# Expert phase of the MoE step: gather order on the Pool queue and prefetch for the overflow-block loop

A Trainium2 kernel in raw Bass, reviewed for correctness before it was run.

## The reference

~~~python
import jax, jax.numpy as jnp
from jax import lax
import numpy as np
D_MODEL = 1024
BATCH = 1
SEQ = 1024
DEPTH = 1
DEC_BATCH = 8
DEC_SEQ = 4
PAST_LEN = 8192
PAGE_SIZE = 128
BRANCH_WIDTH = D_MODEL // 2
N_BRANCHES = 3
CONV_A_WIDTH = 31
CONV_A_GROUPS = 8
SGU_CHUNK = 128
SGU_HEADS = 8
CONV_C_WIDTH = 3
N_GROUPS = 4
EXPERTS_PER_GROUP = 8
N_EXPERTS = N_GROUPS * EXPERTS_PER_GROUP
TOP_K = 2
D_FF_EXPERT = D_MODEL // 2
MOE_BLOCK = 128
IN_COLS = 7 * BRANCH_WIDTH + N_BRANCHES * D_MODEL
EPS = 1e-6
kernel_name = "hybrid_conv_sgu_shortconv_hmoe_step"
def rms_norm(x, g):
    xf = x.astype(jnp.float32)
    y = xf * lax.rsqrt(jnp.mean(xf * xf, axis=-1, keepdims=True) + EPS)
    return (y * g.astype(jnp.float32)).astype(x.dtype)
def layer_norm(x, g, b, n_groups=1):
    shp = x.shape
    xf = x.astype(jnp.float32).reshape(shp[:-1] + (n_groups, shp[-1] // n_groups))
    mu = jnp.mean(xf, axis=-1, keepdims=True)
    xc = xf - mu
    var = jnp.mean(xc * xc, axis=-1, keepdims=True)
    y = (xc * lax.rsqrt(var + EPS)).reshape(shp)
    return (y * g.astype(jnp.float32) + b.astype(jnp.float32)).astype(x.dtype)
def causal_dwconv(x, hist, w):
    k = w.shape[0]
    xp = jnp.concatenate([hist.astype(x.dtype), x], axis=1)
    y = lax.conv_general_dilated(xp, w[:, None, :].astype(x.dtype), window_strides=(1,),
                                 padding='VALID', dimension_numbers=('NWC', 'WIO', 'NWC'),
                                 feature_group_count=x.shape[-1])
    return y, xp[:, -(k - 1):]
def chunk_spatial_mix(v, w_s, b_s):
    n, t, c = v.shape
    n_chunks = -(-t // SGU_CHUNK)
    pad = n_chunks * SGU_CHUNK - t
    vp = jnp.pad(v, ((0, 0), (0, pad), (0, 0))).reshape(n, n_chunks, SGU_CHUNK, SGU_HEADS, c // SGU_HEADS)
    mask = jnp.tril(jnp.ones((SGU_CHUNK, SGU_CHUNK), dtype=bool))
    w = jnp.where(mask[None], w_s, 0).astype(v.dtype)
    s = jnp.einsum('hts,bnshd->bnthd', w, vp) + b_s.T.astype(v.dtype)[None, None, :, :, None]
    return s.reshape(n, n_chunks * SGU_CHUNK, c)[:, :t]
def hier_moe(h, w_rg, b_rg, w_re, b_re, w1, w3, w2):
    t, d = h.shape
    hf = h.astype(jnp.float32)
    tok = jnp.arange(t, dtype=jnp.int32)
    g_logits = hf @ w_rg.astype(jnp.float32) + b_rg.astype(jnp.float32)
    g_prob = jax.nn.softmax(g_logits, axis=-1)
    g_sel = jnp.argmax(g_logits, axis=-1).astype(jnp.int32)
    e_logits = (hf @ w_re.astype(jnp.float32) + b_re.astype(jnp.float32)).reshape(t, N_GROUPS, EXPERTS_PER_GROUP)
    e_in = e_logits[tok, g_sel]
    top_v, top_i = lax.top_k(e_in, TOP_K)
    gate = jax.nn.softmax(top_v, axis=-1) * g_prob[tok, g_sel][:, None]
    expert = g_sel[:, None] * EXPERTS_PER_GROUP + top_i.astype(jnp.int32)
    a = t * TOP_K
    e_flat = expert.reshape(a)
    tok_flat = jnp.repeat(tok, TOP_K)
    order = jnp.argsort(e_flat)
    e_sorted = e_flat[order]
    tok_sorted = tok_flat[order]
    w_sorted = gate.reshape(a)[order]
    counts = jnp.zeros((N_EXPERTS,), jnp.int32).at[e_flat].add(1)
    starts = jnp.cumsum(counts) - counts
    padded = (counts + MOE_BLOCK - 1) // MOE_BLOCK * MOE_BLOCK
    pends = jnp.cumsum(padded)
    pstarts = pends - padded
    dest = pstarts[e_sorted] + (jnp.arange(a, dtype=jnp.int32) - starts[e_sorted])
    n_blocks = -(-a // MOE_BLOCK) + N_EXPERTS
    rows = jnp.zeros((n_blocks * MOE_BLOCK, d), h.dtype).at[dest].set(h[tok_sorted])
    block_e = jnp.minimum(jnp.searchsorted(pends, jnp.arange(n_blocks, dtype=jnp.int32) * MOE_BLOCK,
                                           side='right'), N_EXPERTS - 1)
    def expert_block(args):
        xb, e = args
        return (jax.nn.silu(xb @ w1[e]) * (xb @ w3[e])) @ w2[e]
    y_rows = lax.map(expert_block, (rows.reshape(n_blocks, MOE_BLOCK, d), block_e)).reshape(n_blocks * MOE_BLOCK, d)
    contrib = y_rows[dest] * w_sorted[:, None].astype(y_rows.dtype)
    return jnp.zeros((t, d), y_rows.dtype).at[tok_sorted].add(contrib)
def trunk_layer(x, c, hist_a, hist_c, norm1_g, norm2_g, w_ada, b_ada, w_in, a_dw_w, a_dw_b,
                a_norm_g, a_norm_b, b_norm_g, b_norm_b, b_spatial_w, b_spatial_b, c_conv_w,
                w_branch, w_out, w_router_g, b_router_g, w_router_e, b_router_e, w1, w3, w2):
    n, t, d = x.shape
    wd = BRANCH_WIDTH
    mod = (jax.nn.silu(c) @ w_ada + b_ada)[:, None, :]
    sh1, sc1, g1, sh2, sc2, g2 = jnp.split(mod, 6, axis=-1)
    h = rms_norm(x, norm1_g) * (1 + sc1) + sh1
    z = h @ w_in
    a_val, a_gt, b_u, b_v, c_b, c_c, c_h, gates = jnp.split(z, [wd * i for i in range(1, 8)], axis=-1)
    a = a_val * jax.nn.sigmoid(a_gt)
    a, new_hist_a = causal_dwconv(a, hist_a, a_dw_w)
    a = jax.nn.silu(layer_norm(a + a_dw_b, a_norm_g, a_norm_b, CONV_A_GROUPS))
    u = jax.nn.gelu(b_u)
    v = layer_norm(jax.nn.gelu(b_v), b_norm_g, b_norm_b)
    bb = u * chunk_spatial_mix(v, b_spatial_w, b_spatial_b)
    ch, new_hist_c = causal_dwconv(c_c * c_h, hist_c, c_conv_w)
    cc = c_b * ch
    br = jnp.einsum('ntgc,gcd->ntgd', jnp.stack([a, bb, cc], axis=2), w_branch)
    gsig = jax.nn.sigmoid(gates.reshape(n, t, N_BRANCHES, d))
    mixed = jnp.sum(gsig * br, axis=2) @ w_out
    x = x + g1 * mixed
    h2 = rms_norm(x, norm2_g) * (1 + sc2) + sh2
    y = hier_moe(h2.reshape(n * t, d), w_router_g, b_router_g, w_router_e, b_router_e, w1, w3, w2)
    x = x + g2 * y.reshape(n, t, d).astype(x.dtype)
    return x, new_hist_a, new_hist_c, v
def setup_inputs(seed: int = 0) -> dict:
    key = jax.random.key(seed)
    k = jax.random.split(key, 30)
    L, D, W, E, F = DEPTH, D_MODEL, BRANCH_WIDTH, N_EXPERTS, D_FF_EXPERT
    f32 = jnp.float32
    def nrm(i, shape, s):
        return jax.random.normal(k[i], shape, f32) * s
    return {
        "x_prompt": nrm(0, (BATCH, SEQ, D), 1.0),
        "x_sample": nrm(1, (DEC_BATCH, DEC_SEQ, D), 1.0),
        "c_prompt": nrm(2, (BATCH, D), 1.0),
        "c_sample": nrm(3, (DEC_BATCH, D), 1.0),
        "state_conv_a": nrm(4, (L, DEC_BATCH, CONV_A_WIDTH - 1, W), 0.5),
        "state_conv_c": nrm(5, (L, DEC_BATCH, CONV_C_WIDTH - 1, W), 1.0),
        "norm1_g": 1.0 + nrm(6, (L, D), 0.02),
        "norm2_g": 1.0 + nrm(7, (L, D), 0.02),
        "w_ada": nrm(8, (L, D, 6 * D), 0.3 * D ** -0.5),
        "b_ada": nrm(9, (L, 6 * D), 0.02),
        "w_in": nrm(10, (L, D, IN_COLS), D ** -0.5),
        "a_dw_w": nrm(11, (L, CONV_A_WIDTH, W), CONV_A_WIDTH ** -0.5),
        "a_dw_b": nrm(12, (L, W), 0.02),
        "a_norm_g": 1.0 + nrm(13, (L, W), 0.02),
        "a_norm_b": nrm(14, (L, W), 0.02),
        "b_norm_g": 1.0 + nrm(15, (L, W), 0.02),
        "b_norm_b": nrm(16, (L, W), 0.02),
        "b_spatial_w": nrm(17, (L, SGU_HEADS, SGU_CHUNK, SGU_CHUNK), SGU_CHUNK ** -0.5),
        "b_spatial_b": 1.0 + nrm(18, (L, SGU_HEADS, SGU_CHUNK), 0.02),
        "c_conv_w": nrm(19, (L, CONV_C_WIDTH, W), CONV_C_WIDTH ** -0.5),
        "w_branch": nrm(20, (L, N_BRANCHES, W, D), W ** -0.5),
        "w_out": nrm(21, (L, D, D), D ** -0.5),
        "w_router_g": nrm(22, (L, D, N_GROUPS), D ** -0.5),
        "b_router_g": nrm(23, (L, N_GROUPS), 0.01),
        "w_router_e": nrm(24, (L, D, E), D ** -0.5),
        "b_router_e": nrm(25, (L, E), 0.01),
        "w1": nrm(26, (L, E, D, F), D ** -0.5),
        "w3": nrm(27, (L, E, D, F), D ** -0.5),
        "w2": nrm(28, (L, E, F, D), F ** -0.5),
        "final_norm_g": 1.0 + nrm(29, (D,), 0.02),
    }
def reference(x_prompt, x_sample, c_prompt, c_sample, state_conv_a, state_conv_c,
              norm1_g, norm2_g, w_ada, b_ada, w_in, a_dw_w, a_dw_b, a_norm_g, a_norm_b,
              b_norm_g, b_norm_b, b_spatial_w, b_spatial_b, c_conv_w, w_branch, w_out,
              w_router_g, b_router_g, w_router_e, b_router_e, w1, w3, w2, final_norm_g):
    xp, xs = x_prompt, x_sample
    pa, pc, sa, sc, sv = [], [], [], [], []
    for l in range(DEPTH):
        lp = [p[l] for p in (norm1_g, norm2_g, w_ada, b_ada, w_in, a_dw_w, a_dw_b, a_norm_g, a_norm_b,
                             b_norm_g, b_norm_b, b_spatial_w, b_spatial_b, c_conv_w, w_branch, w_out,
                             w_router_g, b_router_g, w_router_e, b_router_e, w1, w3, w2)]
        hza = jnp.zeros((xp.shape[0], CONV_A_WIDTH - 1, BRANCH_WIDTH), xp.dtype)
        hzc = jnp.zeros((xp.shape[0], CONV_C_WIDTH - 1, BRANCH_WIDTH), xp.dtype)
        xp, ha, hc, _ = trunk_layer(xp, c_prompt, hza, hzc, *lp)
        pa.append(ha)
        pc.append(hc)
        xs, ha_s, hc_s, v_s = trunk_layer(xs, c_sample, state_conv_a[l], state_conv_c[l], *lp)
        sa.append(ha_s)
        sc.append(hc_s)
        sv.append(v_s)
    y_prompt = rms_norm(xp, final_norm_g)
    y_sample = rms_norm(xs, final_norm_g)
    new_conv_a_prompt = jnp.stack(pa)
    new_conv_c_prompt = jnp.stack(pc)
    new_conv_a_sample = jnp.stack(sa)
    new_conv_c_sample = jnp.stack(sc)
    new_sgu_v_sample = jnp.stack(sv)
    return (y_prompt, y_sample, new_conv_a_prompt, new_conv_c_prompt, new_conv_a_sample, new_conv_c_sample, new_sgu_v_sample)
_drawn_inputs = setup_inputs
def setup_inputs(seed=0):
    import zlib
    import numpy as np
    out = dict(_drawn_inputs(seed))
    spreads = {}
    factors = {'norm2_g': 6.913,
     'a_dw_b': 8.0,
     'a_norm_g': 8.0,
     'a_norm_b': 8.0,
     'b_norm_g': 2.907,
     'b_norm_b': 2.8,
     'b_spatial_b': 8.0,
     'b_router_g': 8.0,
     'b_router_e': 8.0,
     'final_norm_g': 2.92}
    for name, (base, spread) in spreads.items():
        noise = np.random.default_rng([zlib.crc32(name.encode()), seed]).standard_normal(out[name].shape)
        drawn = base * np.exp(spread * noise) if base else spread * noise
        out[name] = __import__('jax').numpy.asarray(drawn.astype(out[name].dtype))
    for name, factor in factors.items():
        out[name] = (out[name] * factor).astype(out[name].dtype)
    return out
~~~

## The kernel before

This version passed the check below.

Parts that the change does not touch are left out, as marked.

~~~python
import numpy as np
import concourse.bass as bass
from concourse import mybir
from contextlib import ExitStack
F32 = mybir.dt.float32
F32R = mybir.dt.float32r
BF16 = mybir.dt.bfloat16
I32 = mybir.dt.int32
U32 = mybir.dt.uint32
ALU = mybir.AluOpType
ACT = mybir.ActivationFunctionType
AX = mybir.AxisListType
P = 128
D = 1024
KD = D // P
W = D // 2
CW = W // P
SEQ, NS, TS = 1024, 8, 4
SMP = NS * TS
HALF = SEQ // 2
PT = HALF // P
TOK = SEQ + SMP
NT = 2 * PT + 1
KA, KC = 31, 3
HA, HC = KA - 1, KC - 1
HEADS = 8
NE, NG, EG, FF = 32, 4, 8, 512
NR = NG + NE
KF = FF // P
EPS = 1e-6
NB_A, NB_C, NB_B = 0, 2, 1
GELU0 = 1.5957691216057308
GELU1 = GELU0 * 0.044715
MAGIC = 0x5F375A86
BIG = 3.0e38
TPAD = 2048
NBLK = 9
OOB = 4 * TPAD - 1
MAXX = 16
# ... lines 40 to 44 left out
NI = O0 + KD
NSPLIT = O0
AS, CS = HA + TS, HC + TS
NPAR = KA + KC + 3 + NS * HC
PAR_B, PAR_G, PAR_S, PAR_H = KA + KC, KA + KC + 1, KA + KC + 2, KA + KC + 3
N_PAR = 25
N_RT = 12
N_CONST = 17
COL = dict(a_val=0, a_gt=W, b_u=2 * W, b_v=3 * W, c_b=4 * W, c_c=5 * W, c_h=6 * W, gates=7 * W)
def build(nc, x_prompt, x_sample, c_prompt, c_sample, state_conv_a, state_conv_c, norm1_g, norm2_g,
# ... lines 55 to 59 left out
    with ctx:
        def sem(name):
            return ctx.enter_context(nc.semaphore(name))
        mod_dram = nc.dram_tensor("mod_rows", (9, 6 * D), F32, kind="Internal").ap()
        h2_dram = nc.dram_tensor("h2_rows", (TOK, D), F32, kind="Internal").ap()
        x1_dram = nc.dram_tensor("x1_rows", (TOK, D), F32, kind="Internal").ap()
        y_dram = nc.dram_tensor("y_rows", (2 * TPAD, D), F32, kind="Internal").ap()
        table = nc.dram_tensor("slot_table", (NBLK * P * NE, 1), I32, kind="Internal").ap()
        table_rows = table.rearrange("(r e) o -> r (e o)", e=NE)
        base = (nc.sbuf_base + 31) // 32 * 32
        top = [base]
# ... lines 71 to 77 left out
        TG = [HALF, HALF + SMP]
        TM = TG[1]
# ... lines 80 to 210 left out
        scol = [sb(f"scol{s}", [P, 1], I32) for s in range(2)]
        xcol = sb("xcol", [P, 1], I32)
        xtok = sb("xtok", [P, 1], I32)
        cnt = sb("cnt", [NE, 1])
# ... lines 215 to 225 left out
        z = [ctx.enter_context(nc.psum_tensor(f"z{s}", [P, 2, 512], F32)) for s in range(2)]
        q = [ctx.enter_context(nc.psum_tensor(f"q{s}", [P, 2, 512], F32)) for s in range(2)]
# ... lines 228 to 266 left out
        def chunk(t, i):
            return t[:, i, :] if isinstance(i, int) else \
                t[:, bass.ds(i, 1), :].rearrange("p o t -> p (o t)")
        def zparts(s, g):
            return [(z[s][:, 0, 0:HALF], 0, HALF)] if g == 0 else \
# ... lines 272 to 324 left out
            for n in range(2, KD):
                use(n % 2, "oT", g, n)
        for i in range(PT + 1):
            use(0, "h2T", 1, i), use(1, "lg", 1, i)
        use(0, "rank"), use(1, "cnt"), use(1, "pos"), use(1, "list")
        def q_wait_free(pe, *name, more=0):
            s, n = QUSE[name]
            if n:
                pe.wait_ge(q_free[s], n + more)
            return s
        def q_wait_ready(eng, *name, more=0):
            s, n = QFILL[name]
            eng.wait_ge(q_ready[s], n + 1 + more)
            return s
        def q_wait_read(eng, *name, more=0):
            s, n = QUSE[name]
            eng.wait_ge(q_free[s], n + 1 + more)
        def before_wait(eng, n):
            n = n if isinstance(n, int) else eng.to_reg(n)
            eng.wait_ge(c_in, 32)
            return n
        def tiles(g):
            return [(t, P) for t in range(PT)] + ([(PT, SMP)] if g else [])
        def x_rows(g, t):
            return x_sample.rearrange("n t d -> (n t) d") if t == PT else \
                x_prompt[0, (g * PT + t) * P:(g * PT + t + 1) * P, :]
        XT = [(g, t, rows) for g in range(2) for t, rows in tiles(g)]
        XN = {(g, t): n for n, (g, t, _) in enumerate(XT)}
        XUSE = {(g, t): sum(1 for gg, tt, _ in XT[:n] if tt % 2 == t % 2) for n, (g, t, _) in enumerate(XT)}
        rt_const, tab_out = sem("rt_const"), sem("tab_out")
        rt_m = sem("rt_m")
        rt_e = sem("rt_e")
        oh_ok, wk_ok = sem("oh_ok"), sem("wk_ok")
        dst_ok, tab_sc = sem("dst_ok"), sem("tab_sc")
        tb_in, tok_ok = sem("tb_in"), sem("tok_ok")
        row_ok, xls_ok, xrow_ok = sem("row_ok"), sem("xls_ok"), sem("xrow_ok")
        xg0_ok, gcol_ok, scol_ok = sem("xg0_ok"), sem("gcol_ok"), sem("scol_ok")
        m_w13, m_w2, m_xg, m_sc = ([sem(f"{n}{s}") for s in range(2)] for n in ("m_w13", "m_w2", "m_xg", "m_sc"))
        m_T, m_xT, m_H, m_sg, m_g, m_G, m_gT, m_Y, m_y = (
            sem(n) for n in ("m_T", "m_xT", "m_H", "m_sg", "m_g", "m_G", "m_gT", "m_Y", "m_y"))
        o_w, o_c, o_x, o_sc = (sem(n) for n in ("o_w", "o_c", "o_x", "o_sc"))
        f_in = [sem(f"f_in{s}") for s in range(2)]
        f_par, f_a, f_sum, f_sq, f_y = (sem(n) for n in ("f_par", "f_a", "f_sum", "f_sq", "f_y"))
        f_out = [sem(f"f_out{s}") for s in range(2)]
        def dense_done(eng):
            eng.wait_ge(item_mm, 2 * NI)
            eng.wait_ge(h2_out, 16 * NT)
            eng.wait_ge(x1_out, 16 * NT)
            eng.wait_ge(x1_sq, NT)
            q_wait_read(eng, "lg", 1, PT)
        def expert_rows(w, e):
            return w[0, bass.ds(e, 1)].rearrange("o (p k) f -> p (o k) f", p=P)
        def moe_sync(sp):
            def load13(e, s):
                for j, w in enumerate((w1, w3)):
                    sp.dma_start(w13[s][:, j], expert_rows(w, e)).then_inc(m_w13[s], 16)
            def load2(e, s):
                sp.dma_start(w2s[s][:], expert_rows(w2, e)).then_inc(m_w2[s], 16)
            sp.wait_ge(item_mm, item_no(1, O0 // 2, 0))
            load13(0, 0)
            dense_done(sp)
            load2(0, 0)
            load13(1, 1)
            load2(1, 1)
            with sp.Fori(0, NE // 2 - 1) as r:
                for s in range(2):
                    sp.wait_ge(m_H, r * 2 + (s + 1))
                    load13(r * 2 + (s + 2), s)
                    sp.wait_ge(m_Y, r * 2 + (s + 1))
                    load2(r * 2 + (s + 2), s)
            sp.wait_ge(xrow_ok, 1)
            sp.wait_ge(m_Y, NE)
            n = sp.value_load(xrow[0:1, 0, MAXX:MAXX + 1], min_val=0, max_val=MAXX)
            with sp.If(n > 0):
                with sp.Fori(0, n) as i:
                    e = sp.value_load(xrow[0:1, 1, bass.ds(i, 1)], min_val=0, max_val=NE - 1)
                    b = sp.value_load(xrow[0:1, 2, bass.ds(i, 1)], min_val=1, max_val=NBLK - 1)
                    for j, w in enumerate((w1, w3)):
                        sp.dma_start(w13[0][:, j], expert_rows(w, e)).then_inc(o_w, 16)
                    sp.dma_start(w2s[0][:], expert_rows(w2, e)).then_inc(o_w, 16)
                    sp.dma_start(xcol[:], table[bass.ds(b * (P * NE), P * NE), :].rearrange(
                        "(r e) o -> r e o", e=NE)[:, bass.ds(e, 1), :].rearrange("r e o -> r (e o)"), allow_slow_non_contiguous=True).then_inc(o_w, 16)
                    n_ = before_wait(sp, i * 16 + 16)
                    sp.wait_ge(o_sc, n_)
            for s in range(2):
                sp.wait_ge(m_sc[s], 16 * (NE // 2))
            def final_load(r, s, rows):
                r0 = r * (2 * P) + s * P
                sp.dma_start(x1a[0:rows, s, :], x1_dram[bass.ds(r0, rows), :]).then_inc(f_in[s], 16)
                for k in range(2):
                    sp.dma_start(yin[0:rows, s, k, :], y_dram[bass.ds(r0 + k * TPAD, rows), :]).then_inc(f_in[s], 16)
            final_load(0, 0, P)
            final_load(0, 1, P)
            with sp.Fori(1, PT) as r:
                for s in range(2):
                    sp.wait_ge(f_sum, r * 2 + (s - 1))
                    final_load(r, s, P)
            sp.wait_ge(f_sum, NT - 2)
            final_load(PT, 0, SMP)
        def moe_gpsimd(pool):
            dense_done(pool)
            pool.memset(xg[0][:], 0.0).then_inc(xg0_ok, 1)
            pool.drain()
            pool.memset(xg[1][:], 0.0).then_inc(xg0_ok, 1)
            pool.wait_ge(dst_ok, 1)
            pool.wait_ge(tab_out, 16)
            for t in range(NT):
                rows = P if t < NT - 1 else SMP
                for k in range(2):
                    pool.indirect_dma_start(table, bass.IndirectOffsetOnAxis(ap=dsti[0:rows, k, t:t + 1], axis=0),
                                            vali[0:rows, k, t:t + 1], None, bounds_check=NBLK * P * NE - 1,
                                            oob_is_err=False).then_inc(tab_sc, 16)
            pool.wait_ge(tab_sc, 16 * 2 * NT)
            pool.dma_start(tb0[:], table_rows[0:P, :]).then_inc(tb_in, 16)
            pool.wait_ge(tok_ok, 1)
            def gather_dma(s, col, done):
                pool.indirect_dma_start(xg[s][:], None, h2_dram, bass.IndirectOffsetOnAxis(ap=col[:, 0:1], axis=0),
                                        bounds_check=TOK - 1, oob_is_err=False).then_inc(done, 16)
            def scatter_dma(s, col, done):
                pool.indirect_dma_start(y_dram, bass.IndirectOffsetOnAxis(ap=col[:, 0:1], axis=0), ysb[s][:], None,
                                        bounds_check=2 * TPAD - 1, oob_is_err=False).then_inc(done, 16)
            def gather(e, s):
                if first(e) >= 2:
                    pool.wait_ge(m_T, e - 1)
                pool.tensor_copy(gcol[s][:], tok0[:, bass.ds(e, 1)]).then_inc(gcol_ok, 1)
                n_ = before_wait(pool, e + 1)
                pool.wait_ge(gcol_ok, n_)
                gather_dma(s, gcol[s], m_xg[s])
            def scatter(e, s, r):
                if first(r):
                    pool.wait_ge(m_sc[s], r * 16)
                pool.tensor_copy(scol[s][:], tb0[:, bass.ds(e, 1)]).then_inc(scol_ok, 1)
                n_ = before_wait(pool, e + 1)
                pool.wait_ge(scol_ok, n_)
                pool.wait_ge(m_y, e + 1)
                scatter_dma(s, scol[s], m_sc[s])
            pool.wait_ge(xg0_ok, 2)
            for s in range(2):
                gather(s, s)
            for s in range(2):
                gather(s + 2, s)
                scatter(s, s, 0)
            with pool.Fori(1, NE // 2 - 1) as r:
                for s in range(2):
                    gather(r * 2 + (s + 2), s)
                    scatter(r * 2 + s, s, r)
            for s in range(2):
                scatter(NE - 2 + s, s, NE // 2 - 1)
            pool.wait_ge(xrow_ok, 1)
            for s in range(2):
                pool.wait_ge(m_sc[s], 16 * (NE // 2))
            n = pool.value_load(xrow[0:1, 0, MAXX:MAXX + 1], min_val=0, max_val=MAXX)
            with pool.If(n > 0):
                with pool.Fori(0, n) as i:
                    n_ = before_wait(pool, i + 1)
                    pool.wait_ge(o_c, n_)
                    gather_dma(0, xtok, o_x)
                    n_ = before_wait(pool, i + (NE + 1))
                    pool.wait_ge(m_y, n_)
                    scatter_dma(0, xcol, o_sc)
            def final_store(r, s, rows, dst):
                pool.wait_ge(f_y, r * 2 + (s + 1))
                pool.dma_start(dst, yacc[0:rows, s, :]).then_inc(f_out[s], 16)
            with pool.Fori(0, PT) as r:
                for s in range(2):
                    final_store(r, s, P, y_prompt[0, bass.ds(r * (2 * P) + s * P, P), :])
            final_store(PT, 0, SMP, y_sample.rearrange("n t d -> (n t) d"))
            pool.wait_ge(f_out[0], 16 * (PT + 1))
            pool.wait_ge(f_out[1], 16 * PT)
            pool.wait_ge(st_out, 16 * (3 + 2 * NS))
        def step_T(pe, e, s):
            if first(e):
                pe.wait_ge(m_xT, e)
            for k in range(KD):
                last = pe.transpose(q[0][:, k // 4, (k % 4) * P:(k % 4 + 1) * P],
                                    xg[s][:, :].rearrange("p (c k) -> p k c", k=KD)[:, k, :], ident[:])
            last.then_inc(m_T, 1)
        def step_H(pe, e, s):
            pe.wait_ge(m_xT, e + 1)
            if first(e):
                pe.wait_ge(m_g, e)
            for k in range(KD):
                for j in range(2):
                    last = pe.matmul(z[0][:, j, :], xT[s][:, k, :], w13[s][:, j, k, :], start=(k == 0), stop=(k == KD - 1))
            last.then_inc(m_H, 1)
        def step_G(pe, e):
            pe.wait_ge(m_g, e + 1)
# ... lines 512 to 516 left out
        def step_Y(pe, e, s):
# ... lines 518 to 520 left out
            for k in range(KF):
                for j in range(2):
                    last = pe.matmul(z[1][:, j, :], gT[:, k, :], w2s[s][:, k, j * 512:(j + 1) * 512],
                                     start=(k == 0), stop=(k == KF - 1))
            last.then_inc(m_Y, 1)
        def moe_tensor(pe):
            s = q_wait_free(pe, "rank")
            pe.wait_ge(oh_ok, 1)
            pe.wait_ge(rt_const, N_RT)
            for t in range(NT):
                out = q[s][:, 0, t * NE:(t + 1) * NE]
                for j in range(t):
                    pe.matmul(out, oneb[:], ohs[:, j, :], start=(j == 0), stop=False)
                last = pe.matmul(out, tri[:], ohs[:, t, :], start=(t == 0), stop=True)
            last.then_inc(q_ready[s], 1)
            s = q_wait_free(pe, "cnt")
# ... lines 537 to 540 left out
            pe.wait_ge(row_ok, 1)
            pe.matmul(q[s][0:NE, 0, 0:1], trif[:], rowc[:], start=True, stop=True).then_inc(q_ready[s], 1)
            s = q_wait_free(pe, "list")
            pe.wait_ge(xls_ok, 1)
            pe.matmul(q[s][0:1, 0, 0:MAXX + 1], onef[:, 0:1], xls[:], start=True, stop=True).then_inc(q_ready[s], 1)
            q_wait_read(pe, "rank")
            q_wait_read(pe, "list")
            for s in range(2):
                pe.wait_ge(z_free[s], NI)
            def T(r, s):
                pe.wait_ge(m_xg[s], r * 16 + 16)
                step_T(pe, r * 2 + s, s)
            def H(r, s):
                pe.wait_ge(m_w13[s], r * 32 + 32)
                step_H(pe, r * 2 + s, s)
            def Y(r, s):
                pe.wait_ge(m_w2[s], r * 16 + 16)
                step_Y(pe, r * 2 + s, s)
            T(0, 0)
            H(0, 0)
            T(0, 1)
            step_G(pe, 0)
            H(0, 1)
            T(1, 0)
            Y(0, 0)
            step_G(pe, 1)
            with pe.Fori(1, NE // 2) as r:
                H(r, 0)
                T(r, 1)
                Y(r - 1, 1)
                step_G(pe, r * 2)
                H(r, 1)
                with pe.If(r < NE // 2 - 1):
                    T(r + 1, 0)
                Y(r, 0)
                step_G(pe, r * 2 + 1)
            Y(NE // 2 - 1, 1)
            pe.wait_ge(xrow_ok, 1)
            n = pe.value_load(xrow[0:1, 0, MAXX:MAXX + 1], min_val=0, max_val=MAXX)
            with pe.If(n > 0):
                with pe.Fori(0, n) as i:
                    pe.wait_ge(o_x, i * 16 + 16)
                    step_T(pe, i + NE, 0)
                    pe.wait_ge(o_w, i * 64 + 64)
                    step_H(pe, i + NE, 0)
                    step_G(pe, i + NE)
                    step_Y(pe, i + NE, 0)
        def moe_scalar(act):
            act.wait_ge(rt_m, 1)
            act.activation(wk[:, 0, :], gif[:], ACT.Sigmoid)
            act.activation(wk[:, 1, :], gif[:], ACT.Sigmoid, scale=-1.0)
            act.activation(gd[:], gd[:], ACT.Exp).then_inc(rt_e, 1)
            def rows_T(e, s):
                act.wait_ge(m_T, e + 1)
                act.activation(xT[s][:], q[0][:, :, :].rearrange("p b (k t) -> p (b k) t", t=P), ACT.Copy).then_inc(m_xT, 1)
            def sigm(e):
                act.wait_ge(m_H, e + 1)
                if first(e):
                    act.wait_ge(m_g, e)
                act.activation(hsg[:], z[0][:, 0, :], ACT.Sigmoid).then_inc(m_sg, 1)
            def hidden_T(e):
                act.wait_ge(m_G, e + 1)
                if first(e):
                    act.wait_ge(m_Y, e)
                act.activation(gT[:], q[1][:, 0, :].rearrange("p (k t) -> p k t", t=P), ACT.Copy).then_inc(m_gT, 1)
            rows_T(0, 0)
            sigm(0)
            rows_T(1, 1)
            hidden_T(0)
            sigm(1)
            rows_T(2, 0)
            hidden_T(1)
            with act.Fori(1, NE // 2 - 1) as r:
                for s in range(2):
                    sigm(r * 2 + s)
                    rows_T(r * 2 + (s + 1), 1 - s)
                    hidden_T(r * 2 + s)
            sigm(NE - 2)
            rows_T(NE - 1, 1)
            hidden_T(NE - 2)
            sigm(NE - 1)
            hidden_T(NE - 1)
            act.wait_ge(xrow_ok, 1)
            n = act.value_load(xrow[0:1, 0, MAXX:MAXX + 1], min_val=0, max_val=MAXX)
# ... lines 625 to 634 left out
            def final_tile(r, s, rows):
                t = r * 2 + s
                act.wait_ge(f_in[s], r * 48 + 48)
                if first(r):
                    act.wait_ge(f_out[s], r * 16)
                w0 = wk[0:rows, 0, t:t + 1] if isinstance(t, int) else wk[0:rows, 0, bass.ds(t, 1)]
                act.activation(yacc[0:rows, s, :], yin[0:rows, s, 0, :], ACT.Copy, scale=w0).then_inc(f_a, 1)
                act.wait_ge(f_sum, t + 1)
# ... lines 643 to 653 left out
        def moe_vector(dve):
# ... lines 655 to 749 left out
            dve.wait_ge(rt_e, 1)
            dve.tensor_reduce(gsum[:], gd[:], axis=AX.X, op=ALU.add)
            dve.drain()
            dve.reciprocal(gsum[:], gsum[:])
            dve.drain()
            for k in range(2):
                last = tt(wk[:, k, :], wk[:, k, :], gsum[:], ALU.mult)
            last.then_inc(wk_ok, 1)
            dve.wait_ge(tb_in, 16)
            dve.tensor_scalar(tok0[:], tb0[:], TPAD - 1, None, ALU.bitwise_and).then_inc(tok_ok, 1)
            def hidden(e):
                dve.wait_ge(m_sg, e + 1)
                if first(e):
                    dve.wait_ge(m_G, e)
                tt(gs[:], hsg[:], z[0][:, 0, :], ALU.mult)
                dve.drain()
                tt(gs[:], gs[:], z[0][:, 1, :], ALU.mult).then_inc(m_g, 1)
            def result(e, s, r=None):
                dve.wait_ge(m_Y, e + 1)
                if r is not None and first(r):
                    dve.wait_ge(m_sc[s], r * 16)
                dve.tensor_copy(ysb[s][:], z[1][:, :, :].rearrange("p b c -> p (b c)")).then_inc(m_y, 1)
            hidden(0)
            hidden(1)
            result(0, 0, 0)
            hidden(2)
            result(1, 1, 0)
            hidden(3)
            result(2, 0, 1)
            with dve.Fori(2, NE // 2) as r:
                hidden(r * 2)
                result(r * 2 - 1, 1, r - 1)
                hidden(r * 2 + 1)
                result(r * 2, 0, r)
            result(NE - 1, 1, NE // 2 - 1)
            for s in range(2):
                dve.wait_ge(m_sc[s], 16 * (NE // 2))
            n = dve.value_load(xrow[0:1, 0, MAXX:MAXX + 1], min_val=0, max_val=MAXX)
            with dve.If(n > 0):
                with dve.Fori(0, n) as i:
                    dve.wait_ge(o_w, i * 64 + 64)
                    dve.tensor_scalar(xtok[:], xcol[:], TPAD - 1, None, ALU.bitwise_and).then_inc(o_c, 1)
                    hidden(i + NE)
                    result(i + NE, 0)
            def final_tile(r, s, rows):
                t = r * 2 + s
                acc, xr = yacc[0:rows, s, :], x1a[0:rows, s, :]
                w1_ = wk[0:rows, 1, t:t + 1] if isinstance(t, int) else wk[0:rows, 1, bass.ds(t, 1)]
                dve.wait_ge(f_a, t + 1)
                dve.scalar_tensor_tensor(acc, yin[0:rows, s, 1, :], w1_, acc, ALU.mult, ALU.add)
                dve.drain()
                tt(acc, acc, g2b[0:rows, 1 if rows == SMP else 0, :], ALU.mult)
                dve.drain()
                tt(acc, acc, xr, ALU.add).then_inc(f_sum, 1)
                dve.wait_ge(f_sq, t + 1)
                dve.tensor_scalar(fv[0:rows, :], fss[0:rows, s:s + 1], 1.0 / D, EPS, ALU.mult, ALU.add)
                rsqrt(fy[0:rows, :], fv[0:rows, :], ft[0:rows, :])
                dve.drain()
                dve.scalar_tensor_tensor(acc, acc, fy[0:rows, 0:1], fgb[0:rows, :], ALU.mult, ALU.mult).then_inc(f_y, 1)
            dve.wait_ge(f_par, 16 * (2 + NS))
            final_tile(0, 0, P)
            final_tile(0, 1, P)
            with dve.Fori(1, PT) as r:
                final_tile(r, 0, P)
                final_tile(r, 1, P)
            final_tile(PT, 0, SMP)
        w_in_v = w_in[0].rearrange("(k p) c -> p k c", p=P)
        w_br_v = w_branch[0].rearrange("b (k p) c -> p b k c", p=P)
        w_out_v = w_out[0].rearrange("(k p) c -> p k c", p=P)
        ada_v = w_ada[0].rearrange("(k p) c -> p k c", p=P)
        @block.sync
        def _(sp):
            def load(g, u, s, src, kn=KD):
                if first(u) == 0 or first(u) > O0 // 2:
                    if g or first(u):
                        sp.wait_ge(item_mm, item_no(g, u, s) - 1)
                else:
                    n_ = before_wait(sp, split_no(g, u, s) - 1)
                    sp.wait_ge(wlo_ok, n_)
                sp.dma_start(w_raw[s][:, 0:kn, :], src).then_inc(w_in_sem[s], 16)
            def cols_of(name, i):
                return w_in_v[:, :, bass.ds(i * P + COL[name], P)]
            def load_ada(j):
                s = j % 2
# ... lines 834 to 842 left out
            for g in range(2):
# ... lines 844 to 856 left out
                for b, n0 in ((NB_C, GC0), (NB_B, GB0), (NB_A, GA0)):
                    with sp.Fori(0, KD) as i:
                        load(g, i + n0 // 2, 0, cols_of("gates", i + b * KD))
                        load(g, i + n0 // 2, 1, w_br_v[:, b, :, bass.ds(i * P, P)], CW)
                load(g, O0 // 2, 0, w_out_v[:, :, 0:P])
                load(g, O0 // 2, 1, w_out_v[:, :, P:2 * P])
                with sp.Fori(1, KD // 2) as i:
                    for s in range(2):
                        load(g, i + O0 // 2, s, w_out_v[:, :, bass.ds(i * (2 * P) + s * P, P)])
            moe_sync(sp)
        @block.gpsimd
        def _(pool):
# ... lines 869 to 914 left out
            pool.wait_ge(rt_const, 5)
            pool.dma_start(table.rearrange("(p n) o -> p (n o)", p=P), tinit[:]).then_inc(tab_out, 16)
            for m, n in ((tri, P), (trif, NE)):
                pool.affine_select(out=m[:], in_=m[:], compare_op=ALU.is_gt, fill=0.0, base=0,
                                   pattern=[[1, n]], channel_multiplier=-1).then_inc(rt_const, 1)
                pool.drain()
            pool.iota(io32[:], pattern=[[1, NE]], base=0, channel_multiplier=0,
                      allow_small_or_imprecise_dtypes=True).then_inc(rt_const, 1)
            pool.drain()
            pool.iota(io16[:], pattern=[[1, MAXX]], base=0, channel_multiplier=0,
                      allow_small_or_imprecise_dtypes=True).then_inc(rt_const, 1)
            pool.drain()
            pool.iota(thr[:], pattern=[[P, NBLK - 1]], base=P, channel_multiplier=0,
                      allow_small_or_imprecise_dtypes=True).then_inc(rt_const, 1)
            pool.drain()
            pool.iota(bval[:], pattern=[[NE, NBLK - 1]], base=NE, channel_multiplier=1,
                      allow_small_or_imprecise_dtypes=True).then_inc(rt_const, 1)
            pool.drain()
            pool.iota(vali[:], pattern=[[TPAD, 2], [P, NT]], base=0, channel_multiplier=1).then_inc(rt_const, 1)
# ... lines 934 to 945 left out
            def tail_out(g, t, rows):
                r0 = t * P + g * PT * P
                pool.dma_start(x1_dram[bass.ds(r0, rows), :], chunk(xres, t)[0:rows, :]).then_inc(x1_out, 16)
                n_ = before_wait(pool, PT * g + t + 1)
                pool.wait_ge(h2_ok, n_)
                pool.dma_start(h2_dram[bass.ds(r0, rows), :], h2s[0:rows, :]).then_inc(h2_out, 16)
            for g in range(2):
                if g == 1:
# ... lines 954 to 988 left out
        def _(act):
# ... lines 990 to 1071 left out
            for g in range(2):
                T = TG[g]
# ... lines 1074 to 1112 left out
                def b_chunk(i, kn=KD):
# ... lines 1114 to 1118 left out
                    if g:
                        act.activation(v_tok[0:SMP, PT, bass.ds(i * P, P)], q[s][0:SMP, 1, 0:P], ACT.Copy)
                    act.activation(v_tok[:, 0:PT, bass.ds(i * P, P)],
                                   q[s][:, 0, :].rearrange("p (t c) -> p t c", c=P), ACT.Copy).then_inc(q_free[s], 1)
                if g:
# ... lines 1124 to 1181 left out
                def out_item(j, s, ready=None):
# ... lines 1183 to 1190 left out
                    g1 = modT[:, n, 0:1] if isinstance(n, int) else \
                        modT[:, bass.ds(n, 1), 0:1].rearrange("p a b -> p (a b)")
                    for src, t0, t1 in zparts(s, g):
                        last = act.activation(ot[s][:, t0:t1], src, ACT.Copy, scale=g1)
# ... lines 1195 to 1221 left out
        def _(dve):
# ... lines 1223 to 1308 left out
            def conv_taps(g, c, k, first_tap=False):
                src = chunk(a_in, c)
                wt = parT[:, c, k:k + 1] if isinstance(k, int) else parT[:, c, bass.ds(k, 1)]
                parts = [(conv[:, c, 0:HALF], src[:, bass.ds(k, HALF)])]
                if g:
                    parts.append((seqs(conv[:, c, HALF:TM]),
                                  src[:, HA + HALF:].rearrange("p (n t) -> p n t", t=AS)[:, :, bass.ds(k, TS)]))
                dve.drain()
                for out, x in parts:
# ... lines 1318 to 1322 left out
            def tail_h2(g, t, rows=P):
                n = PT * g + t
                if first(n):
                    dve.wait_ge(h2_out, n * 16)
                    q_wait_ready(dve, "h2T", g, 0, more=t - 1) if first(t) else q_wait_ready(dve, "h2T", 0, PT - 1)
                y = r2y[0:rows, t:t + 1] if isinstance(t, int) else r2y[0:rows, bass.ds(t, 1)]
                dve.scalar_tensor_tensor(h2s[0:rows, :], chunk(xres, t)[0:rows, :], y, A2[0:rows, :], ALU.mult, ALU.mult)
                dve.drain()
                tt(h2s[0:rows, :], h2s[0:rows, :], B2[0:rows, :], ALU.add).then_inc(h2_ok, 1)
            def tail_logits(g, t, rows=P):
                s = q_wait_ready(dve, "lg", g, 0, more=t)
                dst = logit[0:rows, t + PT * g, :] if isinstance(t, int) else \
                    logit[0:rows, bass.ds(t, 1), :].rearrange("p o r -> p (o r)")
                tt(dst, q[s][0:rows, 0, 0:NR], rb[0:rows, :], ALU.add).then_inc(q_free[s], 1)
            def tail_start(g):
# ... lines 1338 to 1344 left out
            for g in range(2):
                T = TG[g]
# ... lines 1347 to 1382 left out
                def c_chunk(i, u, s0, taps):
# ... lines 1384 to 1404 left out
                    for k in range(KC):
                        dve.drain()
                        wt = parT[:, i, KA + k:KA + k + 1] if isinstance(i, int) else \
                            parT[:, bass.ds(i, 1), KA + k:KA + k + 1].rearrange("p a b -> p (a b)")
                        parts = [(cv[:, 0:HALF], p_in[:, k:k + HALF])]
                        if g:
# ... lines 1411 to 1425 left out
                    tt(chunk(act0_lo, i)[:, 0:T], cv[:, 0:T], chunk(act0_hi, i)[:, 0:T].bitcast(F32),
                       ALU.subtract).then_inc(clo_ok, 1)
                conv_taps(g, 0, 0, True)
                with dve.Fori(0, CW // 2) as i:
                    c_chunk(i * 2, i * 3 + C0 // 2, 0, [i * 15 + (1 + k) for k in range(8)])
# ... lines 1431 to 1457 left out
                if g:
                    dve.wait_ge(x1_out, 16 * PT)
                conv_taps(g, 1, 0, True)
                b_chunk(0, range(1, 9))
                with dve.Fori(1, CW - 1) as i:
# ... lines 1463 to 1495 left out
                def spatial(t, rows=P):
# ... lines 1497 to 1509 left out
                    tt(ut, tmp, ut, ALU.mult).then_inc(bb_ok, 1)
                conv_taps(g, 2, 0, True)
                q_wait_read(dve, "vT", g, CW - 1)
                if g:
# ... lines 1514 to 1567 left out
                centre(range(3))
                conv_taps(g, 3, 0, True)
                gated(NB_B, GB0, 0)
                inverse(range(3))
# ... lines 1572 to 1590 left out
                def out_smp(j, s):
                    if not g:
                        return
                    n = j * 2 + (2 * KD + s)
                    g1 = modT[:, n, 1:9] if isinstance(n, int) else modT[:, bass.ds(n, 1), 1:9].rearrange("p a b -> p (a b)")
                    dve.wait_ge(ot_ok, j * 2 + (s + 1))
                    tt(seqs(ot[s][:, HALF:TM]), seqs(zsample(s)), g1.unsqueeze(2).to_broadcast([P, NS, TS]),
                       ALU.mult).then_inc(z_free[s], 1)
                def out_add(j, s):
# ... lines 1600 to 1603 left out
                    lo = j * (2 * P) + s * P
                    x = xres[:, 0:PT, bass.ds(lo, P)]
                    if g:
                        xx = xres[0:SMP, PT, bass.ds(lo, P)]
                        tt(xx, q[s][0:SMP, 1, 0:P], xx, ALU.add)
                    tt(x, q[s][:, 0, :].rearrange("p (t c) -> p t c", c=P), x, ALU.add).then_inc(q_free[s], 1)
# ... lines 1610 to 1649 left out
        def _(pe):
# ... lines 1651 to 1724 left out
            for g in range(2):
                T = TG[g]
# ... lines 1727 to 1770 left out
                def spatial(t, rows=P):
# ... lines 1772 to 1775 left out
                    for h in range(HEADS):
                        ws = wsT[:, h, :] if t < PT else wsS[:, h, :]
                        last = pe.matmul(q[s][64 * (h % 2):64 * (h % 2) + 64, 0, (h // 2) * rows:(h // 2 + 1) * rows],
                                         v_tok[0:rows, t, 64 * h:64 * h + 64], ws, start=True, stop=True)
                    last.then_inc(q_ready[s], 1)
                spatial(0)
# ... lines 1782 to 1794 left out
                def mean(c, n_cnv):
                    s = q_wait_free(pe, "mu", g, c)
                    pe.wait_ge(cnv_ok, n_cnv)
                    last = pe.matmul(q[s][:, 0, :], blk64[:], conv[:, c, 0:HALF], start=True, stop=True)
                    if g:
                        last = pe.matmul(q[s][:, 1, 0:SMP], blk64[:], conv[:, c, HALF:TM], start=True, stop=True)
                    last.then_inc(q_ready[s], 1)
                def variance(cs):
                    s = q_wait_free(pe, "var", g, cs[0])
                    for c in cs:
                        pe.wait_ge(asq_ok, CW * g + c + 1)
                        for t, rows in tiles(g):
                            o = (c * (PT + 1) + t) * 2
                            last = pe.matmul(q[s][0:rows, 0, o:o + 2], a_in[:, c, t * P:t * P + rows], blk2[:], start=True, stop=True)
                    last.then_inc(q_ready[s], 1)
                def spread(c, n_rs):
                    s = q_wait_free(pe, "bc", g, c)
                    pe.wait_ge(rs_ok, n_rs)
                    for t, rows in tiles(g):
                        for j in range(2):
                            last = pe.matmul(q[s][64 * j:64 * j + 64, t // PT, (t % PT) * P:(t % PT) * P + rows],
                                             rs_y[0:rows, c, t, j:j + 1].to_broadcast([rows, 64]),
                                             ident[0:rows, 0:rows], start=True, stop=True)
                    last.then_inc(q_ready[s], 1)
                for c in range(3):
# ... lines 1820 to 1880 left out
_INS = ["x_prompt", "x_sample", "c_prompt", "c_sample", "state_conv_a", "state_conv_c", "norm1_g", "norm2_g",
# ... lines 1882 to 1884 left out
_OUTS = [(1, SEQ, D), (NS, TS, D), (1, 1, HA, W), (1, 1, HC, W), (1, NS, HA, W), (1, NS, HC, W), (1, NS, TS, W)]
def kernel(**inputs):
# ... lines 1887 to 1890 left out
    for name in _INS:
        a = np.ascontiguousarray(inputs[name])
        arrays[f"in_{name}_dram"] = a
        args.append(nc.dram_tensor(f"in_{name}_dram", a.shape, mybir.dt.from_np(a.dtype), kind="ExternalInput").ap())
    for i, shape in enumerate(_OUTS):
        args.append(nc.dram_tensor(f"out_{i}_dram", shape, F32, kind="ExternalOutput").ap())
# ... lines 1897 to 1900 left out
~~~

## The change

The change pulls each expert's row gather one step earlier in the Pool stream, so that gather e+3 is issued ahead of scatter e and the PE transposes wait less for their rows. In the overflow loop the index column gets its own semaphore, `o_i`, and is loaded before the weights, so that the token gather can start while the weights are still arriving. SP also begins overflow loads once the last even expert has released slot 0, without waiting for the odd expert that uses slot 1.

~~~diff
--- before.py
+++ after.py
@@ -361,9 +361,9 @@
         xg0_ok, gcol_ok, scol_ok = sem("xg0_ok"), sem("gcol_ok"), sem("scol_ok")
         m_w13, m_w2, m_xg, m_sc = ([sem(f"{n}{s}") for s in range(2)] for n in ("m_w13", "m_w2", "m_xg", "m_sc"))
         m_T, m_xT, m_H, m_sg, m_g, m_G, m_gT, m_Y, m_y = (
             sem(n) for n in ("m_T", "m_xT", "m_H", "m_sg", "m_g", "m_G", "m_gT", "m_Y", "m_y"))
-        o_w, o_c, o_x, o_sc = (sem(n) for n in ("o_w", "o_c", "o_x", "o_sc"))
+        o_i, o_w, o_c, o_x, o_sc = (sem(n) for n in ("o_i", "o_w", "o_c", "o_x", "o_sc"))
         f_in = [sem(f"f_in{s}") for s in range(2)]
         f_par, f_a, f_sum, f_sq, f_y = (sem(n) for n in ("f_par", "f_a", "f_sum", "f_sq", "f_y"))
         f_out = [sem(f"f_out{s}") for s in range(2)]
         def dense_done(eng):
@@ -392,19 +392,21 @@
                     load13(r * 2 + (s + 2), s)
                     sp.wait_ge(m_Y, r * 2 + (s + 1))
                     load2(r * 2 + (s + 2), s)
             sp.wait_ge(xrow_ok, 1)
-            sp.wait_ge(m_Y, NE)
+            sp.wait_ge(m_H, NE - 1)
+            sp.wait_ge(m_Y, NE - 1)
             n = sp.value_load(xrow[0:1, 0, MAXX:MAXX + 1], min_val=0, max_val=MAXX)
             with sp.If(n > 0):
                 with sp.Fori(0, n) as i:
                     e = sp.value_load(xrow[0:1, 1, bass.ds(i, 1)], min_val=0, max_val=NE - 1)
                     b = sp.value_load(xrow[0:1, 2, bass.ds(i, 1)], min_val=1, max_val=NBLK - 1)
+                    sp.dma_start(xcol[:], table[bass.ds(b * (P * NE), P * NE), :].rearrange(
+                        "(r e) o -> r e o", e=NE)[:, bass.ds(e, 1), :].rearrange("r e o -> r (e o)"),
+                        allow_slow_non_contiguous=True).then_inc(o_i, 16)
                     for j, w in enumerate((w1, w3)):
                         sp.dma_start(w13[0][:, j], expert_rows(w, e)).then_inc(o_w, 16)
                     sp.dma_start(w2s[0][:], expert_rows(w2, e)).then_inc(o_w, 16)
-                    sp.dma_start(xcol[:], table[bass.ds(b * (P * NE), P * NE), :].rearrange(
-                        "(r e) o -> r e o", e=NE)[:, bass.ds(e, 1), :].rearrange("r e o -> r (e o)"), allow_slow_non_contiguous=True).then_inc(o_w, 16)
                     n_ = before_wait(sp, i * 16 + 16)
                     sp.wait_ge(o_sc, n_)
             for s in range(2):
                 sp.wait_ge(m_sc[s], 16 * (NE // 2))
@@ -458,17 +460,22 @@
                 pool.wait_ge(scol_ok, n_)
                 pool.wait_ge(m_y, e + 1)
                 scatter_dma(s, scol[s], m_sc[s])
             pool.wait_ge(xg0_ok, 2)
+            for e in range(3):
+                gather(e, e % 2)
+            gather(3, 1)
+            scatter(0, 0, 0)
+            gather(4, 0)
+            scatter(1, 1, 0)
+            with pool.Fori(1, NE // 2 - 2) as r:
+                gather(r * 2 + 3, 1)
+                scatter(r * 2, 0, r)
+                gather(r * 2 + 4, 0)
+                scatter(r * 2 + 1, 1, r)
+            gather(NE - 1, 1)
             for s in range(2):
-                gather(s, s)
-            for s in range(2):
-                gather(s + 2, s)
-                scatter(s, s, 0)
-            with pool.Fori(1, NE // 2 - 1) as r:
-                for s in range(2):
-                    gather(r * 2 + (s + 2), s)
-                    scatter(r * 2 + s, s, r)
+                scatter(NE - 4 + s, s, NE // 2 - 2)
             for s in range(2):
                 scatter(NE - 2 + s, s, NE // 2 - 1)
             pool.wait_ge(xrow_ok, 1)
             for s in range(2):
@@ -580,9 +587,9 @@
             with pe.If(n > 0):
                 with pe.Fori(0, n) as i:
                     pe.wait_ge(o_x, i * 16 + 16)
                     step_T(pe, i + NE, 0)
-                    pe.wait_ge(o_w, i * 64 + 64)
+                    pe.wait_ge(o_w, i * 48 + 48)
                     step_H(pe, i + NE, 0)
                     step_G(pe, i + NE)
                     step_Y(pe, i + NE, 0)
         def moe_scalar(act):
@@ -786,9 +793,9 @@
                 dve.wait_ge(m_sc[s], 16 * (NE // 2))
             n = dve.value_load(xrow[0:1, 0, MAXX:MAXX + 1], min_val=0, max_val=MAXX)
             with dve.If(n > 0):
                 with dve.Fori(0, n) as i:
-                    dve.wait_ge(o_w, i * 64 + 64)
+                    dve.wait_ge(o_i, i * 16 + 16)
                     dve.tensor_scalar(xtok[:], xcol[:], TPAD - 1, None, ALU.bitwise_and).then_inc(o_c, 1)
                     hidden(i + NE)
                     result(i + NE, 0)
             def final_tile(r, s, rows):
~~~

## The check

The check is the build for the chip, then a run in the instruction-level simulator with its race detector on. The run must end, and the outputs must be finite and agree with the reference within bounds. The ways it can end:

A. it passes
B. a data race: two accesses to the same memory (SBUF, PSUM or DRAM) that nothing orders, a PSUM bank conflict among them
C. a semaphore race: a wait that different increments can meet, or an increment or clear that is not ordered with a wait and can change what the wait sees
D. deadlock or hang: instructions wait on each other for ever, whether the build finds the cycle, the simulator stops, or the run times out
E. NaN or inf turns up in an output or on the way
F. wrong values: finite, but they differ from the reference by more than the check allows
G. a read of memory that was never written or still holds another tile's data, or an access out of bounds
H. the build refuses the kernel: no space, an operand or instruction that the hardware rules do not allow, or a check of the builder such as low-precision accumulation
I. the chip stops the program with an error

## The review, before the run

**Coverage of the new Pool schedule.** The prologue gathers 0, 1, 2, 3, 4 and scatters 0, 1. `pool.Fori(1, NE // 2 - 2)` runs r = 1..13. It gathers 2r+3 (5..29) and 2r+4 (6..30), and it scatters 2r and 2r+1 (2..27). The tail gathers 31 and scatters 28, 29, 30, 31. Each expert appears once, in rising order, and the slot always equals the parity. The exact waits `gcol_ok >= e+1` and `scol_ok >= e+1` therefore still match their increments. The r values 14 and 15 in the tail give `m_sc[s] >= 224` and `240`, which is correct.

**xg and gcol reuse.** Gather e waits `m_T >= e-1`, so T(e-2) has finished reading `xg[s]`. T(e-2) itself waited on `m_xg[s]`, so gather e-2 has also finished with `gcol[s]`. `gather(2, 0)` waits for 1, `gather(3, 1)` for 2 and `gather(4, 0)` for 3. T's wait `m_xg[s] >= r*16+16` cannot be met by a later gather, since that gather is issued only after T completes.

**Deadlock.** PE order is T0 H0 T1 G0 H1 T2 Y0 G1, then H2 T3 Y1 G2 H3 T4 Y2, and so on.
- Scatter k needs Y(k), which follows T(k+2). Gather k+2 precedes scatter k-1, so it is already issued.
- Gather k+3 needs T(k+1), which precedes Y(k-1), and scatter k-1 has already waited for that. In steady state it hardly blocks.
- In the prologue, `gather(3, 1)` needs only T1, and `gather(4, 0)` needs T2, which needs gather 2 and `hidden(0)`. Neither depends on a scatter.
- DVE's `result(2, 0, 1)` waits for scatter 0. Scatter 0 needs only Y0 and `result(0, 0, 0)`.
- At the end, scatter 29 needs Y29, which follows T31, and gather 31 comes before it.

**ysb and scol.** `m_sc[s] >= r*16` still guards both. These waits did not change in meaning.

**Earlier overflow loads.** Slot 0 is last read by H(30) and Y(30). The waits `m_H >= NE - 1` and `m_Y >= NE - 1` are 31, which is exactly the completion of those two steps. H(31) and Y(31) read slot 1. The earlier writes of slot 0 by `load13(30, 0)` and `load2(30, 0)` were waited on by PE before those reads. `final_load` still follows `m_sc >= 256` on both slots. That implies `m_y >= 32` and therefore Y(31), so dropping `m_Y >= NE` exposes nothing there.

**o_i and o_w counts.** Each trip adds 16 to `o_i` and 3×16 = 48 to `o_w`. DVE waits `i*16+16` and PE waits `i*48+48`. PE's wait covers both w13 halves and w2s, so `step_Y` is covered too. The next trip's increments come only after `o_sc >= 16(i+1)`. That follows scatter i, `m_y`, Y and H, so no increment of a later trip can meet an earlier wait.

**xcol and xtok.** The xcol DMA is followed by DVE's `o_i` wait, then `o_c`, then Pool's gather through xtok. The scatter reads xcol after `m_y`, which DVE raises after the `o_i` wait. Rewriting xcol waits for `o_sc`. Rewriting xtok waits for the next `o_i`, which also follows `o_sc`. The same chain protects `ysb[0]` in later trips. The slot table was complete before the first gather, through `tab_sc`.

**xg[0] in overflow.** Pool still waits for both `m_sc` totals before its loop, and T(30) lies well before that point.

**Operands and numerics.** Access patterns, dtypes, PSUM tiles and arithmetic are unchanged. Column indices reach at most 31 of 32. Multiplying a loop variable by 48 already occurs in `r * 48 + 48`. Only one semaphore is added.

**Least trusted place.** The relaxed SP waits ahead of the overflow loop deserve the least trust, together with the unseen ScalarE overflow lines, which would break if they waited on the old `o_w` total. ScalarE's part there needs `m_T`, `m_H` and `m_G`, plus `m_g` and `m_Y` before it rewrites `hsg` and `gT`, so such a wait is unlikely.

Chances: A 0.91, B 0.03, C 0.01, D 0.02, E 0.005, F 0.01, G 0.005, H 0.01, I 0.00.

Forecast: A.

## The result

The version passed the check.

## Which parts matter

Each of these was run through the same check:

- the change without its part at lines 396 to 396 (from `sp.wait_ge(m_Y, NE)`) of the kernel before: passed the check
- the change without its part at lines 584 to 790 (from `pe.wait_ge(o_w, i * 64 + 64)`) of the kernel before: deadlocked ("DeadlockException: Deadlock detected! / simulate(): machine quiescent with 7 timeline(s) still parked — deadlock: /   core 0 I-1318: parked on SemWait { wait: SyncWait { sync_type: semaphore, id: 194, ant_name: Some("o_c"), wait_mode: sem_ge_reg, wait_value: None, wait_reg: Some("Pool_tmp_1313") }, receive_overhead_ns: 8 }")

## Why

**The overflow path runs in this check.** The run without the part at lines 584 to 790 shows it. That version keeps `i * 64 + 64` in both PE and DVE, while SP now adds 16 to `o_i` and only 3 × 16 = 48 to `o_w` per trip. The report names a Pool timeline parked on `o_c`. Pool waits on `o_c` only inside `pool.If(n > 0)`, so `n` was at least 1. How many trips run is not shown.

**The deadlock, in code order.** In trip 0, SP issues the four loads and then waits on `o_sc`. DVE's `dve.wait_ge(o_w, i * 64 + 64)` stands before the `tensor_scalar` that raises `o_c`. Pool's `pool.wait_ge(o_c, n_)` stands before the gather that raises `o_x` and before the scatter that raises `o_sc`.
- DVE asks for 64 and `o_w` stops at 48.
- Pool therefore waits on DVE, and both SP and PE wait on Pool.
- SP's next increments of `o_w` stand behind its `o_sc` wait.

The report prints one parked wait of seven, with its value in a register. That this is trip 0, and where the others stand, comes from this count.

**Why the full change is right there.** DVE's `dve.wait_ge(o_i, i * 16 + 16)` matches the single load of `xcol`. PE's `pe.wait_ge(o_w, i * 48 + 48)` matches the three weight loads. The Trainium skill's page "DMA: Bandwidth & Descriptors" says that only the full increment means all data has landed. It also warns that a wait on a semaphore shared by DMAs in flight can pass early, filled by a later DMA. Here PE waits for the sum of all three loads, and the next trip's loads come only after `o_sc`, so nothing later can fill the count. A PE wait of 32 per trip could let `step_Y` read `w2s[0]` while its load is still in flight (not run).

**Early overflow loads.** In the last PE trip, r = 15, the order is H(30), T(31), Y(29), G(30), H(31), Y(30), G(31), then Y(31) after the loop. `m_Y >= 31` therefore means Y(30) is complete, and H(30) stands before it. Slot 0 is free, and Y(31) reads `w2s[1]`. With `NE - 2` in both waits, Y(30) could still be reading `w2s[0]` while SP rewrites it (not run). The run that keeps `sp.wait_ge(m_Y, NE)` passed as well, so the earlier wait is not needed for correctness and matters only for when the loads start.

**Gather order.** From expert 2 on, gather e waits for `m_T >= e - 1`, so T(e-2) has read the same `xg` slot. In PE's order T(k+1) precedes Y(k-1), so gather k+3 never needs a result that scatter k, issued after it, must release. The bounds close: r = 1..13 gathers 5 to 30, and the tail gathers 31. With the old upper bound, r = 14 would gather 31 and then column 32 of a 32-column table (not run).

**Not settled.** No run leaves the Pool reordering out, so its safety rests on the full pass and the counting above. The helper `first` and the ScalarE overflow lines are not printed. No time is printed, so any gain in speed is unknown.

## On a chip

The pass leaves the speed of the earlier gathers and overflow loads open. By the Trainium skill's page "SBUF — State Buffer", a DMA issued from GpSimd can be starved of descriptors while VectorE runs in a 2-port perf mode, so how soon a gather really starts must be measured. The orderings rest on semaphore waits in the code and on each engine's program order, and nothing shown reports a run on a chip.

## The review in hindsight

The forecast was right. The deciding step was the paragraph on `o_i` and `o_w`: it set 16 and 48 increments per trip against DVE's and PE's waits, and saw that `o_sc` separates the trips. The run that kept 64 deadlocked, so this was a place where a half-made edit fails.

The review put its least trust in the relaxed SP waits. It had worked them out correctly: 31 is the completion of H(30) and Y(30). The run with the old wait also passed, so both forms hold. One small omission is that the `m_H` wait adds nothing, since PE's order puts H(30) and H(31) before Y(30).

The doubt about the ScalarE overflow lines was fair, since they are left out, and the pass now covers them for the trips that ran. The gather schedule was traced expert by expert with correct numbers, though no separate run tests it.

## What to carry to other kernels

When one DMA of a group moves to its own semaphore, recount the old semaphore per trip and change every engine that waits on it in the same edit. A wait left at 64 per trip when the total is now 48 stops the whole loop, and the report may name an engine other than the one that holds the stale wait. When a wait is relaxed by one step in a two-slot scheme, write out the consumer's last trip and check that the new count covers the last reader of the slot being overwritten, and whether anything else relied on the old count.
